# A change to a kernel

A Trainium2 kernel in Tile. Each change is traced through the code before it is run; then its result is given, and at the end why.

## The inputs

From the reference program:

~~~python
D_MODEL = 2048
BATCH = 1
SEQ = 256
DEPTH = 2
N_RET_HEADS = 8
RET_HEAD_DIM = 128
RET_WIDTH = N_RET_HEADS * RET_HEAD_DIM
N_MLA_HEADS = 8
MLA_NOPE_DIM = 128
MLA_ROPE_DIM = 64
MLA_QK_DIM = MLA_NOPE_DIM + MLA_ROPE_DIM
MLA_V_DIM = 128
MLA_Q_RANK = 512
MLA_KV_RANK = 512
MLA_WIDTH = N_MLA_HEADS * MLA_V_DIM
MIX_WIDTH_A = RET_WIDTH + MLA_WIDTH
SPLIT_A = (RET_WIDTH, 2 * RET_WIDTH, 3 * RET_WIDTH,
           3 * RET_WIDTH + MLA_Q_RANK,
           3 * RET_WIDTH + MLA_Q_RANK + MLA_KV_RANK,
           3 * RET_WIDTH + MLA_Q_RANK + MLA_KV_RANK + MLA_ROPE_DIM)
IN_WIDTH_A = SPLIT_A[-1] + MIX_WIDTH_A
CONV_WIDTH = D_MODEL
CONV_KERNEL = 31
IN_WIDTH_C = 3 * CONV_WIDTH
CHUNK = 128
Q_BLOCK = 128
ROPE_BASE = 10000.0
EPS = 1e-6
N_EVEN = (DEPTH + 1) // 2
N_ODD = DEPTH // 2
kernel_name = 'hybrid_retention_mla_conformer'
_drawn_inputs = setup_inputs
def setup_inputs(seed: int = 0) -> dict:
    key = jax.random.key(seed)
    ks = jax.random.split(key, 24)
    f32 = jnp.float32
    def nrm(k, shape, scale):
        return jax.random.normal(k, shape, f32) * scale
    def gain(k, shape):
        return 1.0 + 0.02 * jax.random.normal(k, shape, f32)
    x = jax.random.normal(ks[0], (BATCH, SEQ, D_MODEL), f32)
    offs = jax.random.randint(ks[1], (BATCH, 1), 0, 1024, dtype=jnp.int32)
    positions = offs + jnp.arange(SEQ, dtype=jnp.int32)[None, :]
    E, O = N_EVEN, N_ODD
    return {
        'x': x,
        'positions': positions,
        'a_norm_g': gain(ks[2], (E, D_MODEL)),
        'a_w_in': nrm(ks[3], (E, D_MODEL, IN_WIDTH_A), D_MODEL ** -0.5),
        'a_q_a_norm_g': gain(ks[4], (E, MLA_Q_RANK)),
        'a_w_q_b': nrm(ks[5], (E, MLA_Q_RANK, N_MLA_HEADS * MLA_QK_DIM), MLA_Q_RANK ** -0.5),
        'a_kv_a_norm_g': gain(ks[6], (E, MLA_KV_RANK)),
        'a_w_kv_b': nrm(ks[7], (E, MLA_KV_RANK, N_MLA_HEADS * (MLA_NOPE_DIM + MLA_V_DIM)), MLA_KV_RANK ** -0.5),
        'a_q_norm_g': gain(ks[8], (E, MLA_QK_DIM)),
        'a_k_norm_g': gain(ks[9], (E, MLA_QK_DIM)),
        'a_ret_norm_g': gain(ks[10], (E, RET_WIDTH)),
        'a_w_out': nrm(ks[11], (E, MIX_WIDTH_A, D_MODEL), MIX_WIDTH_A ** -0.5),
        'c_norm_g': gain(ks[12], (O, D_MODEL)),
        'c_w_in': nrm(ks[13], (O, D_MODEL, IN_WIDTH_C), D_MODEL ** -0.5),
        'c_conv_w': nrm(ks[14], (O, CONV_KERNEL, CONV_WIDTH), CONV_KERNEL ** -0.5),
        'c_conv_b': 0.02 * jax.random.normal(ks[15], (O, CONV_WIDTH), f32),
        'c_ln_g': gain(ks[16], (O, CONV_WIDTH)),
        'c_ln_b': 0.02 * jax.random.normal(ks[17], (O, CONV_WIDTH), f32),
        'c_w_out': nrm(ks[18], (O, CONV_WIDTH, D_MODEL), CONV_WIDTH ** -0.5),
    }
def setup_inputs(seed=0):
    import zlib
    import numpy as np
    out = dict(_drawn_inputs(seed))
    spreads = {}
    factors = {'a_norm_g': 3.225,
     'a_q_a_norm_g': 8.0,
     'a_kv_a_norm_g': 8.0,
     'a_q_norm_g': 8.0,
     'a_k_norm_g': 8.0,
     'a_ret_norm_g': 20.629,
     'c_norm_g': 6.096,
     'c_conv_b': 11.728,
     'c_ln_g': 26.868,
     'c_ln_b': 26.642}
    for name, (base, spread) in spreads.items():
        noise = np.random.default_rng([zlib.crc32(name.encode()), seed]).standard_normal(out[name].shape)
        drawn = base * np.exp(spread * noise) if base else spread * noise
        out[name] = __import__('jax').numpy.asarray(drawn.astype(out[name].dtype))
    for name, factor in factors.items():
        out[name] = (out[name] * factor).astype(out[name].dtype)
    return out
~~~

## The kernel

This version passes the check below. Parts that the changes do not touch are left out, as marked.

~~~python
from contextlib import ExitStack
import concourse.bass as bass
import concourse.bacc as bacc
import concourse.tile as tile
from concourse import mybir
F32 = mybir.dt.float32
F32R = mybir.dt.float32r
I32 = mybir.dt.int32
AF = mybir.ActivationFunctionType
ALU = mybir.AluOpType
AX = mybir.AxisListType
PSUM = bass.MemoryType.PSUM
P = 128
T = 256
D = 2048
KT = D // P
EPS = 1e-6
HEADS = 8
RKS = 4
NOPE = 128
ROPE = 64
QK = NOPE + ROPE
# ... lines 23 to 29 stand in the diff
C1 = 6.28125
C2 = 0.0019340515136718750
C3 = TWO_PI - C1 - C2
HALF_PI = 1.5707963267948966
PI_LO = 3.1415925
CA = dict(g=0, invp=16, sgn=17, inv=18)
CA_N = 18 + 32
CB = dict(qa=0, kva=4, ret=8, qn=16, kn=17, cg=18, cb=34, lg=50, lb=66, qr=82, kr=146, cw=210)
CB_1 = 210
CB_N = CB_1 + KT * TAPS
def body(ctx, tc, a):
    nc = tc.nc
    act = nc.scalar.activation
    V = nc.vector
    G = nc.gpsimd
    wpool = ctx.enter_context(tc.tile_pool(name="wpool", bufs=1))
    spool = ctx.enter_context(tc.tile_pool(name="spool", bufs=1))
    cpool = ctx.enter_context(tc.tile_pool(name="cpool", bufs=1))
    tpool = ctx.enter_context(tc.tile_pool(name="tpool", bufs=6))
    mpool = ctx.enter_context(tc.tile_pool(name="mpool", bufs=2))
    psm = ctx.enter_context(tc.tile_pool(name="psm", bufs=4, space=PSUM))
    psx = ctx.enter_context(tc.tile_pool(name="psx", bufs=4, space=PSUM))
    uid = [0]
    def nm(s):
        uid[0] += 1
        return f"{s}_{uid[0]}"
    def slot(i, dt=F32):
        return spool.tile([P, 2048], dt, tag=f"s{i}", name=nm(f"s{i}"))
    def tmp():
        return tpool.tile([P, 512], F32, tag="t", name=nm("t"))
    def small(n=16):
        return mpool.tile([P, n], F32, tag=f"m{n}", name=nm("m"), bufs=12)
    def mmps():
        return psm.tile([P, 512], F32, tag="mm", name=nm("mm"))
    def auxps():
        return psx.tile([P, 512], F32, tag="aux", name=nm("aux"))
    def ts(out, in0, s1, s2, op0, op1, eng=None):
        (eng or V).tensor_scalar(out=out, in0=in0, scalar1=s1, scalar2=s2, op0=op0, op1=op1)
    def tt(out, in0, in1, op, eng=None):
        (eng or V).tensor_tensor(out=out, in0=in0, in1=in1, op=op)
    def stt(out, in0, s, in1, op0, op1):
        V.scalar_tensor_tensor(out=out, in0=in0, scalar=s, in1=in1, op0=op0, op1=op1)
    def two(ap):
        return ap.rearrange("p (a t) -> p a t", a=2)
    def both(ap, n=2):
        return ap.unsqueeze(1).broadcast_to((ap.shape[0], n, ap.shape[1]))
    clock = [0]
    due = []
# ... lines 78 to 83 stand in the diff
            conv_on[0]()
        while True:
            ready = [e for e in due if e[0] <= clock[0] and e[2] is not None]
            if not ready:
                return
# ... lines 89 to 102 stand in the diff
            self.units.append((ap, eng))
            return len(self.units) - 1
        def dma_to(self, u):
            while self.dma_n < min(u + 1, len(self.units)):
# ... lines 107 to 114 stand in the diff
            u, h = divmod(i, 2)
            n = self.units[u][0].shape[1] // 2
            return u, h, n
        def hi_to(self, j):
            while self.hi_n < min(j + 1, 2 * len(self.units)):
                u, h, n = self.part(self.hi_n)
                if h == 0:
                    self.dma_to(u + 2)
                hi = wpool.tile([P, n], F32R, tag="whi", name=nm("whi"), bufs=5)
                act(hi[:, :], self.raw[u][:, h * n:(h + 1) * n], AF.Copy)
                self.hi[self.hi_n] = hi
                self.hi_n += 1
        def lo_to(self, j):
            while self.lo_n < min(j + 1, 2 * len(self.units)):
                u, h, n = self.part(self.lo_n)
                lo = wpool.tile([P, n], F32R, tag="wlo", name=nm("wlo"), bufs=4)
                tt(lo[:, :], self.raw[u][:, h * n:(h + 1) * n], self.hi[self.lo_n][:, :].bitcast(F32),
                   ALU.subtract, self.units[u][1])
                self.lo[self.lo_n] = lo
                self.lo_n += 1
# ... lines 135 to 140 left out
    st = Stream()
# ... lines 142 to 144 left out
        mm(ps, lh, rh, start=start, stop=False, skip_group_check=True)
        mm(ps, lh, rl, start=False, stop=False, skip_group_check=True)
        mm(ps, ll, rh, start=False, stop=stop, skip_group_check=True)
    def rs_chain(out, src, dim):
        n = out.shape[1]
        pn = out.shape[0]
        def t():
            return tmp()[:pn, :n] if n > 16 else small()[:pn, :n]
        v = t()
        ts(v, src, 1.0 / dim, EPS, ALU.mult, ALU.add)
        y = t()
        act(y, v, AF.Ln)
        act(y, y, AF.Exp, scale=-0.5)
        q = t()
        stt(q, y, -0.5, y, ALU.mult, ALU.mult)
        tt(q, q, v, ALU.mult)
        stt(out, q, 1.5, y, ALU.add, ALU.mult)
    u_cq = [st.add(a["w_first"][u], V) for u in range(8)]
    u_ckv = [st.add(a["w_in"][i], V) for i in range(4)]
    u_rv = [[st.add(a["w_rv"][2 * c + h], V) for h in range(2)] for c in range(4)]
    u_qk, u_b = {}, {}
    for h in range(HEADS):
        u_qk[h] = [st.add(a["w_in"][4 + 2 * h + i], V) for i in range(2)]
        if h < 7:
            u_b[h] = st.add(a["w_qb"][h] if h < 3 else a["w_kvb"][(2, 3, 0, 1)[h - 3]], V)
    u_gate = [st.add(a["w_in"][20 + i], V) for i in range(16)]
    u_out = [st.add(a["w_out"][i], V) for i in range(16)]
    u_ab = [st.add(a["c_in"][i], G) for i in range(32)]
    u_cg = [st.add(a["c_in"][32 + i], G) for i in range(16)]
    u_co1 = [st.add(a["c_out1"][i], G) for i in range(8)]
    u_co2 = [st.add(a["c_out2"][i], G) for i in range(8)]
    ca = cpool.tile([P, CA_N], F32, name="ca")
    cb = cpool.tile([P, CB_N], F32, name="cb")
    ident = cpool.tile([P, P], F32, name="ident")
    amask = cpool.tile([P, T], F32, name="amask")
    ones = cpool.tile([P, P], F32, name="ones")
    posi = slot(11, I32)
    G.memset(ones[:, :], 1.0)
    nc.sync.dma_start(ca[:, :], a["ca"])
    xr = [slot(0), slot(1)]
    xh = [slot(2, F32R), slot(3, F32R)]
# ... lines 186 to 198 stand in the diff
            act(kk(xh, k), kk(xr, k), AF.Copy, scale=g)
            stt(kk(xl, k), kk(xr, k), g, kk(xh, k).bitcast(F32), ALU.mult, ALU.subtract)
    sq = slot(6)
    for q in range(8):
        xq = xr[q // 4][:, (q % 4) * 512:(q % 4 + 1) * 512]
        if q == 0:
            tt(sq[:, 0:512], xq, xq, ALU.mult, G)
        else:
# ... lines 207 to 213 stand in the diff
    def token_cols(dst, acc, dim):
        ps = auxps()
        for t in range(2):
            nc.tensor.matmul(ps[:, t:t + 1], acc[:, t * P:(t + 1) * P], ones[:, 0:1], start=True, stop=True)
        rs_chain(dst, ps[:, 0:2], dim)
    def bcast_rs(dst, acc, dim):
        n = dst.shape[1]
        ps = auxps()
        nc.tensor.matmul(ps[:, :n], ones[:, :], acc, start=True, stop=True)
        rs_chain(dst, ps[:, :n], dim)
    def kgroup(units, ncols, nk, rhs, hook=None):
        banks = [mmps() for _ in range(ncols // 2)]
        total = len(units) * nk
        k = 0
        for u in units:
            for h in range(2):
                hi, lo = st.half(u, h)
                for i in range(nk // 2):
                    if hook:
                        hook(k)
                    for c in range(ncols):
                        o = (i * ncols + c) * P
                        mm3(banks[c // 2][:, (c % 2) * T:(c % 2 + 1) * T],
# ... lines 237 to 239 left out
        return banks
    def col(ps, u, rhs):
        for h in range(2):
            hi, lo = st.half(u, h)
# ... lines 244 to 246 left out
    def pair(us, rhs):
        ps = mmps()
        for c in range(2):
            col(ps[:, c * T:(c + 1) * T], us[c], rhs)
        return ps
    def xrhs(k):
        return kk(xh, k), kk(xl, k)
    ch = slot(7, F32R)
    cl = slot(8, F32R)
    rc = cpool.tile([P, 4], F32, name="rc")
    cosR, sinR = e0[:, 0:T], e0[:, T:2 * T]
    rt = e0[:, 512:1024].rearrange("p (w t s d) -> p w t s d", w=2, t=2, s=2)
    krope = e0[:, 1024:1152].rearrange("p (t d) -> p t d", t=2)
    kbase = e0[:, 1152:1280].rearrange("p (t d) -> p t d", t=2)
    x_split(0)
    st.hi_to(1)
    st.lo_to(1)
    x_split(1)
    st.hi_to(3)
    st.lo_to(2)
    def first_hook(k):
        if k % 2 == 0 and k // 2 + 2 < 8:
            x_split(k // 2 + 2)
    cq = kgroup(u_cq, 4, 2, xrhs, first_hook)
    craw = []
# ... lines 272 to 316 stand in the diff
            g = cb[:, CB["qr"] + 64 * w:CB["qr"] + 64 * w + 64]
            for t in range(2):
                c32, s32 = cos[:, T + 32 * t:T + 32 * t + 32], sin[:, T + 32 * t:T + 32 * t + 32]
# ... lines 320 to 338 stand in the diff
        for uh in range(2):
            for h in range(2):
                hi, lo = st.half(u_rv[c][uh], h)
                for i in range(4):
                    k = uh * 8 + h * 4 + i
                    w = slice(i * RVC, (i + 1) * RVC)
                    rh, rl = xrhs(k)
                    for t in range(2):
                        tk = slice(t * P, (t + 1) * P)
                        mm3(pst[t][:, :RVC], (rh[:, tk], rl[:, tk]), (hi[:, w], lo[:, w]), k == 0, k == KT - 1)
        for t in range(2):
            n = RVC if c < 3 else 208
            act(vret[:, t * 1024 + c * RVC:t * 1024 + c * RVC + n], pst[t][:, 0:n], AF.Copy, scale=Rt[:, t:t + 1])
            if c == 3:
                act(krope[:, t, :], pst[t][:, 208:272], AF.Copy, scale=Rt[:, t:t + 1])
    ksq = cpool.tile([P, 2], F32, name="ksq")
    for t in range(2):
        m = tmp()
        act(m[:, 128:192], krope[:, t, :], AF.Square, accum_out=ksq[:, t:t + 1])
        tt(m[:, 0:64], krope[:, t, :], rt[:, 1, t, 0, :], ALU.mult)
        tt(m[:, 64:96], krope[:, t, 32:64], rt[:, 1, t, 1, 0:32], ALU.mult)
        tt(m[:, 96:128], krope[:, t, 0:32], rt[:, 1, t, 1, 32:64], ALU.mult)
        tt(kbase[:, t, :], m[:, 0:64], m[:, 64:128], ALU.add)
    retn = slot(13)
    ring = slot(1)
    def ret_rope(h, ps):
        m1 = ring[:, (h % 2) * 512:(h % 2) * 512 + 512]
        m2 = tmp()
        tt(two(m1), two(ps[:, :]), both(cosR), ALU.mult)
        tt(two(m2[64:128, :]), two(ps[0:64, :]), both(sinR[0:64, :]), ALU.mult)
        tt(two(m2[0:64, :]), two(ps[64:128, :]), both(sinR[64:128, :]), ALU.mult)
        tt(m1, m1, m2[:, :], ALU.add)
        return m1
    def ret_scores(h, m1):
        sps = auxps()
# ... lines 374 to 376 left out
        tt(s[:, 0:T], sps[:, 0:T], dmask[:, h * T:(h + 1) * T], ALU.mult)
        tt(s[:, T:T + P], sps[:, T:T + P], dmask[:, h * T:h * T + P], ALU.mult)
        later(2, lambda: ret_out(h, s))
    rbank = [None]
    def ret_out(h, s):
        if h % 2 == 0:
            rbank[0] = auxps()
# ... lines 384 to 387 left out
        if h % 2 == 1:
            sqr = tmp()
            act(sqr[:, :], rps[:, :], AF.Square)
            later(1, lambda: ret_norm(h - 1, rps, sqr))
    def ret_norm(h0, rps, sqr):
        rr = tmp()
        bcast_rs(rr[:, :], sqr[:, :], P)
        for i in range(2):
            h = h0 + i
            stt(retn[:, h * T:(h + 1) * T], rps[:, i * T:(i + 1) * T], cb[:, CB["ret"] + h:CB["ret"] + h + 1],
                rr[:, i * T:(i + 1) * T], ALU.mult, ALU.mult)
    vm = slot(11)
    qkr = slot(12)
    qT = slot(14)
    kT = []
    rT = slot(6)
    def bproj(u, base):
        pst = [mmps(), mmps()]
        for h in range(2):
            hi, lo = st.half(u, h)
            for i in range(2):
                k = 2 * h + i
                w = slice(i * 512, (i + 1) * 512)
                for t in range(2):
                    sl = slice(base + k * T + t * P, base + k * T + (t + 1) * P)
                    mm3(pst[t][:, :], (ch[:, sl], cl[:, sl]), (hi[:, w], lo[:, w]), k == 0, k == 3)
        return pst
    def evac_tok(dst, off, pst, which):
        for t in range(2):
            o = t * 1024 + off if which != 2 else t * 512
            r = rc[:, 2 * (which == 1) + t:2 * (which == 1) + t + 1]
# ... lines 419 to 446 stand in the diff
            b3 = m2[:, :].rearrange("p (h d) -> p h d", h=8)
            tt(a3, o3, both(rt[:, 0, t, 0, :], 8), ALU.mult)
# ... lines 449 to 456 stand in the diff
            for t in range(2):
                o = t * 1024 + (2 * hp + i) * P
                nc.tensor.transpose(ps[:, i * T + t * P:i * T + (t + 1) * P], nope[:, o:o + P], ident[:, :])
        act(dst[:, hp * 512:(hp + 1) * 512], ps[:, :], AF.Copy, scale=cb[:, CB["qn"] + which:CB["qn"] + which + 1])
    def transpose_rope(which, pp):
        ps = auxps()
        for i in range(2):
            for t in range(2):
# ... lines 465 to 473 stand in the diff
            later(lag + 2, lambda pp=pp: transpose_rope(which, pp))
    nope = slot(0)
    for h in range(HEADS):
        m1 = ret_rope(h, pair(u_qk[h], xrhs))
        later(4, lambda h=h, m1=m1: ret_scores(h, m1))
        if h < 3:
            pst = bproj(u_b[h], 0)
            if h < 2:
# ... lines 482 to 488 stand in the diff
                evac_tok(vm, (h - 3) * 512, pst, 1)
            else:
                if h == 5:
                    nope = slot(0)
# ... lines 493 to 499 stand in the diff
        sps = auxps()
        rb = (h % 2) * 64
        ro = (h // 2) * T
        qn = qT[:, h * T:(h + 1) * T]
        kn = kT[0][:, h * T:(h + 1) * T]
        qr = rT[rb:rb + 64, ro:ro + T]
        kr = rT[rb:rb + 64, 1024 + ro:1024 + ro + T]
        mm = nc.tensor.matmul
        mm(sps[:, 0:P], qn[:, 0:P], kn[:, 0:P], start=True, stop=False)
        mm(sps[:, 0:P], qr[:, 0:P], kr[:, 0:P], start=False, stop=True)
        mm(sps[:, P:384], qn[:, P:T], kn, start=True, stop=False)
        mm(sps[:, P:384], qr[:, P:T], kr, start=False, stop=True)
        s = asl[0][:, (h % 3) * 384:(h % 3 + 1) * 384]
        mx = small()
        cols = [(0, P), (P, 384)]
        for t in range(2):
            c0, c1 = cols[t]
            V.tensor_tensor_reduce(out=s[:, c0:c1], in0=sps[:, c0:c1], in1=amask[:, T - (c1 - c0):T], scale=1.0, scalar=-3.0e38,
                                   op0=ALU.add, op1=ALU.max, accum_out=mx[:, t:t + 1])
        V.tensor_scalar(out=mx[:, 2:4], in0=mx[:, 0:2], scalar1=-SCALE, scalar2=None, op0=ALU.mult)
        for t in range(2):
            c0, c1 = cols[t]
            act(s[:, c0:c1], s[:, c0:c1], AF.Exp, bias=mx[:, 2 + t:3 + t], scale=SCALE, accum_out=mx[:, 4 + t:5 + t])
        later(1, lambda: att_scale(h, s, mx, cols))
    def att_scale(h, s, mx, cols):
        V.reciprocal(mx[:, 6:8], mx[:, 4:6])
        for t in range(2):
            c0, c1 = cols[t]
            V.tensor_scalar(out=s[:, c0:c1], in0=s[:, c0:c1], scalar1=mx[:, 6 + t:7 + t], scalar2=None, op0=ALU.mult)
        later(2, lambda: att_transpose(h, s))
    def att_transpose(h, s):
        pt = auxps()
        for i in range(3):
            nc.tensor.transpose(pt[:, i * P:(i + 1) * P], s[:, i * P:(i + 1) * P], ident[:, :])
        pT = asl[0][:, 1152 + (h % 2) * 384:1152 + (h % 2 + 1) * 384]
        act(pT, pt[:, 0:384], AF.Copy)
        later(1, lambda: att_out(h, pT))
    def att_out(h, pT):
        ops = auxps()
        nc.tensor.matmul(ops[:, 0:T], vm[:, h * P:(h + 1) * P], pT[:, 0:T], start=True, stop=False)
        nc.tensor.matmul(ops[:, P:T], vm[:, 1024 + h * P:1024 + (h + 1) * P], pT[:, T:384], start=False, stop=True)
# ... lines 541 to 586 stand in the diff
    yl = [slot(4, F32R), slot(5, F32R)]
    nh = [slot(6, F32R), slot(1, F32R)]
    nl = []
    e1 = cpool.tile([P, 1280], F32, tag="e", name="e1")
    acc = e1[:, 0:512]
    R1 = cpool.tile([P, T], F32, tag="R", name="R1")
    def cg(k):
        return cb[:, CB["cg"] + k:CB["cg"] + k + 1]
    for j in range(8):
        ps = pair(u_out[2 * j:2 * j + 2], mrhs)
        o = (j % 4) * 512
        xs = x1[j // 4][:, o:o + 512]
        tt(xs, ps[:, :], xs, ALU.add)
        for i in range(2):
            k = 2 * j + i
            act(kk(yh, k), kk(x1, k), AF.Copy, scale=cg(k))
            stt(kk(yl, k), kk(x1, k), cg(k), kk(yh, k).bitcast(F32), ALU.mult, ALU.subtract)
        if j == 0:
            act(acc, xs, AF.Square)
        else:
            m = tmp()
            act(m[:, :], xs, AF.Square)
            tt(acc, acc, m[:, :], ALU.add)
    tt(acc[:, 0:T], acc[:, 0:T], acc[:, T:512], ALU.add)
# ... lines 611 to 625 stand in the diff
        return kk(nh, k), kk(nl, k)
    UP = TAPS - 1 + T
    upt = [slot(13), slot(9), slot(10)]
    def upad(c, lo, n):
        o = (c % 7) * UP + lo
        return upt[c // 7][:, o:o + n]
# ... lines 632 to 647 stand in the diff
    def ds(q):
# ... lines 649 to 673 stand in the diff
        tt(s2[:, 0:T], s2[:, 0:T], s2[:, T:512], ALU.add)
        later(2, norm_conv)
    def norm_conv():
        lps = auxps()
        nc.tensor.matmul(lps[:, 0:T], ones[:, :], s1[:, 0:T], start=True, stop=True)
        nc.tensor.matmul(lps[:, T:512], ones[:, :], s2[:, 0:T], start=True, stop=True)
        mu = tmp()
        V.tensor_scalar(out=mu[:, 0:T], in0=lps[:, 0:T], scalar1=1.0 / D, scalar2=None, op0=ALU.mult)
        m = tmp()
        tt(m[:, 0:T], mu[:, 0:T], mu[:, 0:T], ALU.mult)
        stt(m[:, 0:T], m[:, 0:T], -float(D), lps[:, T:512], ALU.mult, ALU.add)
        ls = cpool.tile([P, T], F32, tag="R", name="ls")
        rs_chain(ls[:, :], m[:, 0:T], D)
        zh.extend([slot(4, F32R), slot(5, F32R)])
        zl.extend([slot(9, F32R), slot(10, F32R)])
        for j in range(8):
            z_todo.append(lambda j=j: z_pair(j, mu, ls))
        z_run()
    gates = [0]
    z_todo = []
    def z_run():
        while z_todo and 8 - len(z_todo) < gates[0]:
            z_todo.pop(0)()
    def z_pair(j, mu, ls):
        o = (j % 4) * 512
        d = ds(j)
        tt(two(d), two(d), both(mu[:, 0:T]), ALU.subtract)
        tt(two(d), two(d), both(ls[:, :]), ALU.mult)
        for i in range(2):
            k = 2 * j + i
            act(kk(dd, k), kk(dd, k), AF.Silu, bias=cb[:, CB["lb"] + k:CB["lb"] + k + 1],
                scale=cb[:, CB["lg"] + k:CB["lg"] + k + 1])
# ... lines 706 to 725 stand in the diff
        act(sg[:, T:512], sg[:, T:512], AF.Sigmoid)
        tt(upad(c, TAPS - 1, T), sg[:, 0:T], sg[:, T:512], ALU.mult)
        conv_add(c)
    def glu(c, ps):
        sg = tmp()
        act(sg[:, 0:T], ps[:, T:512], AF.Sigmoid)
        def f():
            tt(upad(c, TAPS - 1, T), ps[:, 0:T], sg[:, 0:T], ALU.mult)
# ... lines 734 to 756 stand in the diff
    for j in range(8):
        ps = pair(u_cg[2 * j:2 * j + 2], nrhs)
        o = (j % 4) * 512
# ... lines 760 to 768 stand in the diff
        for i in range(n):
            w = 512 // n
            o = (j % 4) * 512 + i * w
            xs = x1[j // 4][:, o:o + w]
            tt(xs, ps[:, i * w:(i + 1) * w], xs, ALU.add)
            nc.sync.dma_start(a["out"][:, j * 512 + i * w:j * 512 + (i + 1) * w], xs)
    banks = kgroup(u_co1, 8, 2, zrhs)
    for j in range(4):
        store(j, banks[j], 1)
    for c in range(8):
        ps = mmps()
        col(ps[:, 0:T], u_co2[c], zrhs)
        xs = x1[1][:, c * T:(c + 1) * T]
        tt(xs, ps[:, 0:T], xs, ALU.add)
        nc.sync.dma_start(a["out"][:, 2048 + c * T:2048 + (c + 1) * T], xs)
def layout(i):
    import numpy as np
    f = np.float32
    A = lambda n: np.asarray(i[n])
    o = {}
# ... lines 789 to 801 left out
    pos = A("positions")[0]
    o["pos"] = np.concatenate([np.broadcast_to(pos[None, :], (P, T)), pos.reshape(2, P).T], 1)
    w = A("a_w_in")[0]
    rq, rk, rv, cq, ckv, kr, gate = np.split(w, [1024, 2048, 3072, 3584, 4096, 4160], axis=1)
    o["w_first"] = kmaj(cq, 2)
    qk = np.stack([rq.reshape(D, HEADS, P), rk.reshape(D, HEADS, P)], 2).reshape(D, -1)
    o["w_in"] = colt(np.concatenate([ckv, qk, gate], 1))
    o["w_rv"] = chunks(np.concatenate([rv, kr], 1), RVC).reshape(4, P, 2, -1).transpose(0, 2, 1, 3).reshape(8, P, -1)
    qb = A("a_w_q_b")[0].reshape(512, HEADS, QK)
    qb = np.concatenate([qb[:, :, :NOPE].reshape(512, -1), qb[:, :, NOPE:].reshape(512, -1)], 1)
    o["w_qb"] = chunks(qb, 512).reshape(3, P, -1)
    kvb = A("a_w_kv_b")[0].reshape(512, HEADS, 2 * P)
# ... lines 814 to 817 left out
    ca_, cb_, cg_ = np.split(cw, 3, axis=1)
# ... lines 819 to 832 left out
    cwt = A("c_conv_w")[0].T.reshape(KT, P, TAPS).transpose(1, 0, 2).reshape(P, -1)
    o["cb"] = np.concatenate([feat(A("a_q_a_norm_g")[0]), feat(A("a_kv_a_norm_g")[0]), feat(A("a_ret_norm_g")[0]),
                              qn[:P, None], kn[:P, None], feat(A("c_norm_g")[0]), feat(A("c_conv_b")[0]),
                              feat(A("c_ln_g")[0]), feat(A("c_ln_b")[0]), rows(qn[P:]), rows(kn[P:]), cwt], 1)
    o["ident"] = np.eye(P, dtype=f)
    tri = np.where(np.arange(P)[None, :] <= np.arange(P)[:, None], 0.0, -1e30).astype(f)
    o["amask"] = np.concatenate([np.zeros((P, P), f), tri], 1)
    lg = np.log1p(-(2.0 ** (-5.0 - np.arange(HEADS))))
    rel = (np.arange(T)[None, :] - np.arange(P)[:, None]).astype(np.float64)
    dm = np.where(rel >= 0, np.exp(lg[:, None, None] * np.maximum(rel, 0.0)[None]), 0.0) * P ** -0.5
    o["dmask"] = dm.transpose(1, 0, 2).reshape(P, -1).astype(f)
# ... lines 844 to 863 left out
~~~

## The check

Each version is built for the chip and then run in the instruction-level simulator with its race detector on. The run must end, and the outputs must be finite and agree with the reference within bounds. A version can fail by a data race, a semaphore race, a deadlock, NaN or inf, wrong values, a read of memory that it has not written, or a refusal by the build. The simulator fills memory that was never written with NaN and refuses most reads of bytes that still belong to an earlier tile. Tile gives a tile its slot at its first write; tiles of one tag take their slots in the order in which the code first writes them, while other ready work may be reordered; a deadlock over slots is found when the kernel is built.

## Change 1, to the kernel above

~~~diff
--- before.py
+++ after.py
@@ -23,7 +23,8 @@
 SCALE = QK ** -0.5
 TAPS = 31
 RVC = 272
-TAP_RATE = 6.4
+TAP_US = 0.4
+TICK_US = 2.6
 ENG = {mybir.EngineType.PE, mybir.EngineType.Activation, mybir.EngineType.DVE}
 MAGIC = 12582912.0
 TWO_PI = 6.283185307179586
@@ -78,6 +79,7 @@
     def later(n, fn):
         due.append((clock[0] + n, len(due), fn))
     conv_on = [None]
+    lanes = [[], []]
     def tick():
         clock[0] += 1
         if conv_on[0]:
@@ -89,14 +91,18 @@
             e = min(ready, key=lambda e: e[:2])
             due[e[1]] = (e[0], e[1], None)
             e[2]()
+    def seq(start, steps, per=1):
+        for i, f in enumerate(steps):
+            later(start + i // per, f)
     def flush():
-        while any(e[2] is not None for e in due):
+        while any(e[2] is not None for e in due) or any(lanes):
             tick()
     class Stream:
         def __init__(self):
             self.units = []
             self.raw = {}
             self.hi = {}
+            self.before = {}
             self.lo = {}
             self.dma_n = self.hi_n = self.lo_n = 0
         def add(self, ap, eng):
@@ -107,8 +113,14 @@
                 i = self.dma_n
                 ap = self.units[i][0]
                 n = ap.shape[1]
+                for f in self.before.get(i, ()):
+                    f()
                 r = wpool.tile([P, n], F32, tag="raw", name=nm("raw"), bufs=3)
-                nc.sync.dma_start(r[:, :], ap)
+                if i == 0:
+                    nc.sync.dma_start(r[:, 0:n // 2], ap[:, 0:n // 2])
+                    nc.sync.dma_start(r[:, n // 2:n], ap[:, n // 2:n])
+                else:
+                    nc.sync.dma_start(r[:, :], ap)
                 self.raw[i] = r
                 self.dma_n += 1
         def part(self, i):
@@ -186,13 +198,27 @@
     xl = [slot(4, F32R), slot(5, F32R)]
     def kk(tiles, k):
         return tiles[k // 8][:, (k % 8) * T:(k % 8 + 1) * T]
+    dmask = slot(10)
+    def x_load(q):
+        nc.sync.dma_start(xr[q // 4][:, (q % 4) * 512:(q % 4 + 1) * 512], a["x"][:, q * 512:(q + 1) * 512])
+    def consts(what):
+        if what == 0:
+            nc.sync.dma_start(posi[:, 0:T + 2], a["pos"])
+            nc.sync.dma_start(cb[:, 0:CB_1], a["cb"][:, 0:CB_1])
+        elif what == 1:
+            nc.sync.dma_start(dmask[:, :], a["dmask"])
+        elif what == 2:
+            nc.sync.dma_start(ident[:, :], a["ident"])
+            nc.sync.dma_start(amask[:, :], a["amask"])
+        else:
+            nc.sync.dma_start(cb[:, CB_1:CB_N], a["cb"][:, CB_1:CB_N])
     for q in range(8):
-        nc.sync.dma_start(xr[q // 4][:, (q % 4) * 512:(q % 4 + 1) * 512], a["x"][:, q * 512:(q + 1) * 512])
-        if 0 < q < 4:
-            st.dma_to(q - 1)
-    dmask = slot(10)
-    G.dma_start(posi[:, 0:T + 2], a["pos"])
-    G.dma_start(cb[:, 0:CB_1], a["cb"][:, 0:CB_1])
+        st.before[u_cq[q]] = [lambda q=q: x_load(q)]
+    st.before[u_ckv[0]] = [lambda: consts(0)]
+    st.before[u_rv[2][0]] = [lambda: consts(1)]
+    st.before[u_rv[3][0]] = [lambda: consts(2)]
+    st.before[u_rv[3][1]] = [lambda: consts(3)]
+    nc.scalar.preload_act_table_set("silu_and_others")
     def x_split(q):
         for k in range(2 * q, 2 * q + 2):
             g = ca[:, k:k + 1]
@@ -207,7 +233,6 @@
             tt(sq[:, 512:1024], xq, xq, ALU.mult, G)
             tt(sq[:, 0:512], sq[:, 0:512], sq[:, 512:1024], ALU.add, G)
     tt(sq[:, 0:256], sq[:, 0:256], sq[:, 256:512], ALU.add, G)
-    G.dma_start(ident[:, :], a["ident"])
     R = cpool.tile([P, T], F32, tag="R", name="R")
     e0 = cpool.tile([P, 1280], F32, tag="e", name="e0")
     Rt = cpool.tile([P, 2], F32, name="Rt")
@@ -272,45 +297,57 @@
     def latent(banks, which):
         base = 1024 * which
         c = craw[0]
-        for b in range(2):
-            tt(two(c[:, base + 512 * b:base + 512 * b + 512]), two(banks[b][:, :]), both(R[:, :]), ALU.mult)
-        s = tmp()
-        s2 = tmp()
-        act(s[:, :], c[:, base:base + 512], AF.Square)
-        act(s2[:, :], c[:, base + 512:base + 1024], AF.Square)
-        tt(s[:, :], s[:, :], s2[:, :], ALU.add)
-        tt(s[:, 0:T], s[:, 0:T], s[:, T:512], ALU.add)
-        later(3, lambda: token_cols(rc[:, 2 * which:2 * which + 2], s, 512))
-        for i in range(4):
+        sums = []
+        def scale():
+            for b in range(2):
+                tt(two(c[:, base + 512 * b:base + 512 * b + 512]), two(banks[b][:, :]), both(R[:, :]), ALU.mult)
+        def squares():
+            s = tmp()
+            s2 = tmp()
+            act(s[:, :], c[:, base:base + 512], AF.Square)
+            act(s2[:, :], c[:, base + 512:base + 1024], AF.Square)
+            sums.extend([s, s2])
+        def add():
+            s, s2 = sums
+            tt(s[:, :], s[:, :], s2[:, :], ALU.add)
+            tt(s[:, 0:T], s[:, 0:T], s[:, T:512], ALU.add)
+        def split(i):
             g = cb[:, CB["qa"] + 4 * which + i:CB["qa"] + 4 * which + i + 1]
             sl = slice(base + i * T, base + (i + 1) * T)
             act(ch[:, sl], c[:, sl], AF.Copy, scale=g)
             stt(cl[:, sl], c[:, sl], g, ch[:, sl].bitcast(F32), ALU.mult, ALU.subtract)
-    def angles():
-        ang = slot(13)
+        steps = [scale, squares, add] + [lambda i=i: (split(i), split(i + 1)) for i in (0, 2)]
+        seq(0, steps)
+        later(6, lambda: token_cols(rc[:, 2 * which:2 * which + 2], sums[0], 512))
+    NA = T + 64
+    ang = slot(13)
+    n_ = ang[:, 2 * NA:4 * NA]
+    red = ang[:, 4 * NA:6 * NA]
+    def angle_a():
         posf = tmp()
         V.tensor_copy(posf[:, 0:T + 2], posi[:, 0:T + 2])
         V.tensor_scalar(out=ang[:, 0:T], in0=posf[:, 0:T], scalar1=ca[:, CA["invp"]:CA["invp"] + 1], scalar2=None, op0=ALU.mult)
         for t in range(2):
             V.tensor_scalar(out=ang[:, T + 32 * t:T + 32 * t + 32], in0=ca[:, CA["inv"]:CA["inv"] + 32],
                             scalar1=posf[:, T + t:T + t + 1], scalar2=None, op0=ALU.mult)
-        NA = T + 64
-        n_ = ang[:, 2 * NA:4 * NA]
-        red = ang[:, 4 * NA:6 * NA]
+    def angle_b():
         ts(n_[:, 0:NA], ang[:, 0:NA], 1.0 / TWO_PI, MAGIC, ALU.mult, ALU.add)
         ts(n_[:, NA:2 * NA], ang[:, 0:NA], 1.0 / TWO_PI, 0.25, ALU.mult, ALU.add)
         V.tensor_scalar(out=n_[:, NA:2 * NA], in0=n_[:, NA:2 * NA], scalar1=MAGIC, scalar2=None, op0=ALU.add)
         V.tensor_scalar(out=n_, in0=n_, scalar1=MAGIC, scalar2=None, op0=ALU.subtract)
+    def angle_c():
         for i in range(2):
             stt(red[:, i * NA:(i + 1) * NA], n_[:, i * NA:(i + 1) * NA], -C1, ang[:, 0:NA], ALU.mult, ALU.add)
+    def angle_d():
         stt(red, n_, -C2, red, ALU.mult, ALU.add)
         stt(red, n_, -C3, red, ALU.mult, ALU.add)
+    def angle_e():
         V.tensor_scalar(out=red[:, NA:2 * NA], in0=red[:, NA:2 * NA], scalar1=HALF_PI, scalar2=None, op0=ALU.add)
         ts(red, red, PI_LO, -PI_LO, ALU.min, ALU.max)
         act(red, red, AF.Sin)
         nc.scalar.preload_act_table_set("natural_log_exp_and_others")
-        return red[:, 0:NA], red[:, NA:2 * NA]
-    def rope_tables(sin, cos):
+    sin, cos = red[:, 0:NA], red[:, NA:2 * NA]
+    def rope_tables():
         tt(cosR, cos[:, 0:T], R[:, :], ALU.mult)
         stt(sinR, sin[:, 0:T], ca[:, CA["sgn"]:CA["sgn"] + 1], R[:, :], ALU.mult, ALU.mult)
         for w in range(2):
@@ -320,19 +357,16 @@
                 tt(two(rt[:, w, t, 0, :]), two(g), both(c32), ALU.mult)
                 stt(rt[:, w, t, 1, 0:32], g[:, 32:64], -1.0, s32, ALU.mult, ALU.mult)
                 tt(rt[:, w, t, 1, 32:64], g[:, 0:32], s32, ALU.mult)
-    sincos = angles()
     def norm_x():
         bcast_rs(R[:, :], sq[:, 0:T], D)
         token_cols(Rt[:, :], sq, D)
         craw.append(slot(6))
         latent(cq, 0)
-        rope_tables(*sincos)
     later(2, norm_x)
+    seq(12, [angle_a, angle_b, angle_c, angle_d, angle_e])
+    later(19, rope_tables)
     ckv = [pair(u_ckv[0:2], xrhs), pair(u_ckv[2:4], xrhs)]
     latent(ckv, 1)
-    G.dma_start(dmask[:, :], a["dmask"])
-    G.dma_start(amask[:, :], a["amask"])
-    G.dma_start(cb[:, CB_1:CB_N], a["cb"][:, CB_1:CB_N])
     vret = slot(9)
     for c in range(4):
         pst = [mmps(), mmps()]
@@ -419,28 +453,35 @@
             act(dst[:, o:o + 512], pst[t][:, :], AF.Copy, scale=r)
     def head_norm(which, t, nope):
         n0 = nope[:, t * 1024:(t + 1) * 1024]
+        out = qkr[:, 1024 * which + t * 512:1024 * which + (t + 1) * 512]
+        o3 = out.rearrange("p (h d) -> p h d", h=8)
         ssum = small()
-        for b in range(2):
-            m = tmp()
-            act(m[:, :], n0[:, b * 512:(b + 1) * 512], AF.Square)
-            V.tensor_reduce(out=ssum[:, 4 * b:4 * b + 4], in_=m[:, :].rearrange("p (h d) -> p h d", h=4), axis=AX.X, op=ALU.add)
-        if which == 0:
-            m = tmp()
-            act(m[:, :], qkr[:, t * 512:(t + 1) * 512], AF.Square)
-            V.tensor_reduce(out=ssum[:, 8:16], in_=m[:, :].rearrange("p (h d) -> p h d", h=8), axis=AX.X, op=ALU.add)
-            tt(ssum[:, 0:8], ssum[:, 0:8], ssum[:, 8:16], ALU.add)
-        else:
-            V.tensor_scalar(out=ssum[:, 0:8], in0=ssum[:, 0:8], scalar1=ksq[:, t:t + 1], scalar2=None, op0=ALU.add)
         r = small()
-        rs_chain(r[:, 0:8], ssum[:, 0:8], QK)
         def per_head(ap, n):
             return ap.unsqueeze(2).broadcast_to((P, 8, n))
-        n3 = n0.rearrange("p (h d) -> p h d", h=8)
-        tt(n3, n3, per_head(r[:, 0:8], NOPE), ALU.mult)
-        out = qkr[:, 1024 * which + t * 512:1024 * which + (t + 1) * 512]
-        o3 = out.rearrange("p (h d) -> p h d", h=8)
-        if which == 0:
-            tt(o3, o3, per_head(r[:, 0:8], ROPE), ALU.mult)
+        def sums():
+            for b in range(2):
+                m = tmp()
+                act(m[:, :], n0[:, b * 512:(b + 1) * 512], AF.Square)
+                V.tensor_reduce(out=ssum[:, 4 * b:4 * b + 4], in_=m[:, :].rearrange("p (h d) -> p h d", h=4), axis=AX.X, op=ALU.add)
+            if which == 0:
+                m = tmp()
+                act(m[:, :], out, AF.Square)
+                V.tensor_reduce(out=ssum[:, 8:16], in_=m[:, :].rearrange("p (h d) -> p h d", h=8), axis=AX.X, op=ALU.add)
+        def chain():
+            if which == 0:
+                tt(ssum[:, 0:8], ssum[:, 0:8], ssum[:, 8:16], ALU.add)
+            else:
+                V.tensor_scalar(out=ssum[:, 0:8], in0=ssum[:, 0:8], scalar1=ksq[:, t:t + 1], scalar2=None, op0=ALU.add)
+            rs_chain(r[:, 0:8], ssum[:, 0:8], QK)
+        def scale():
+            n3 = n0.rearrange("p (h d) -> p h d", h=8)
+            tt(n3, n3, per_head(r[:, 0:8], NOPE), ALU.mult)
+            if which == 0:
+                tt(o3, o3, per_head(r[:, 0:8], ROPE), ALU.mult)
+            else:
+                tt(o3, both(kbase[:, t, :], 8), per_head(r[:, 0:8], ROPE), ALU.mult)
+        def rotate():
             m1 = tmp()
             m2 = tmp()
             a3 = m1[:, :].rearrange("p (h d) -> p h d", h=8)
@@ -449,8 +490,7 @@
             tt(b3[:, :, 0:32], o3[:, :, 32:64], both(rt[:, 0, t, 1, 0:32], 8), ALU.mult)
             tt(b3[:, :, 32:64], o3[:, :, 0:32], both(rt[:, 0, t, 1, 32:64], 8), ALU.mult)
             tt(out, m1[:, :], m2[:, :], ALU.add)
-        else:
-            tt(o3, both(kbase[:, t, :], 8), per_head(r[:, 0:8], ROPE), ALU.mult)
+        return [sums, chain, scale] + ([rotate] if which == 0 else [])
     def transpose_nope(which, dst, nope, hp):
         ps = auxps()
         for i in range(2):
@@ -465,9 +505,10 @@
                 o = 1024 * which + t * 512 + (2 * pp + i) * P
                 nc.tensor.transpose(ps[:, i * T + t * P:i * T + (t + 1) * P], qkr[:, o:o + P], ident[:, :])
         act(rT[:, 1024 * which + pp * 512:1024 * which + (pp + 1) * 512], ps[:, :], AF.Copy)
-    def heads_to_features(which, dst, nope, lag):
-        for t in range(2):
-            head_norm(which, t, nope)
+    def heads_to_features(which, dst, nope):
+        steps = [f for t in range(2) for f in head_norm(which, t, nope)]
+        seq(1, steps)
+        lag = 2 + len(steps)
         for hp in range(4):
             later(lag + hp // 2, lambda hp=hp: transpose_nope(which, dst, nope, hp))
         for pp in range(2):
@@ -482,7 +523,7 @@
                 evac_tok(nope, h * 512, pst, 0)
             else:
                 evac_tok(qkr, 0, pst, 2)
-                heads_to_features(0, qT, nope, 5)
+                heads_to_features(0, qT, nope)
         elif h < 7:
             pst = bproj(u_b[h], 1024)
             if h < 5:
@@ -493,7 +534,7 @@
                 evac_tok(nope, (h - 5) * 512, pst, 1)
                 if h == 6:
                     kT.append(slot(7))
-                    heads_to_features(1, kT[0], nope, 5)
+                    heads_to_features(1, kT[0], nope)
     att = []
     asl = []
     def att_scores(h):
@@ -541,46 +582,53 @@
         if h == 0:
             att.append(slot(1))
         act(att[0][:, h * T:(h + 1) * T], ops[:, 0:T], AF.Copy)
+    ATT0 = 8
+    LAST = ATT0 + 2 * HEADS - 1
     def att_start():
         asl.append(slot(10))
         for h in range(HEADS):
             later(2 * h, lambda h=h: att_scores(h))
+        later(2 * HEADS - 1, mix_start)
         later(2 * HEADS + 3, att_end)
     gt = [slot(0), slot(8)]
     mh, ml, x1 = [], [], []
-    ready = [0, False]
+    state = dict(gates=0, limit=0, mixed=0)
+    def mix_start():
+        mh.append(slot(9, F32R))
+        ml.append(slot(12, F32R))
+        nc.scalar.preload_act_table_set("silu_and_others")
+        state["limit"] = 4
+        mix_next()
     def att_end():
-        mh.extend([slot(9, F32R), slot(10, F32R)])
-        ml.extend([slot(12, F32R), slot(7, F32R)])
+        mh.append(slot(10, F32R))
+        ml.append(slot(7, F32R))
         x1.extend([slot(14), slot(11)])
         for i in range(2):
             G.dma_start(x1[i][:, :], a["x"][:, i * 2048:(i + 1) * 2048])
-        nc.scalar.preload_act_table_set("silu_and_others")
-        ready[1] = True
-        mix_to(ready[0])
-    mixed = [0]
-    def mix_to(n):
-        while mixed[0] < n:
-            j = mixed[0]
-            mixed[0] += 1
-            src = retn if j < 4 else att[0]
-            o = (j % 4) * 512
-            m = tmp()
-            g = gt[j // 4][:, o:o + 512]
-            act(g, g, AF.Silu)
-            tt(m[:, :], src[:, o:o + 512], g, ALU.mult)
-            act(mh[j // 4][:, o:o + 512], m[:, :], AF.Copy)
-            tt(ml[j // 4][:, o:o + 512], m[:, :], mh[j // 4][:, o:o + 512].bitcast(F32), ALU.subtract)
-    later(7, att_start)
+        state["limit"] = 8
+    def mix_next():
+        j = state["mixed"]
+        if j < min(state["limit"], state["gates"]):
+            state["mixed"] += 1
+            mix(j)
+        if j < 7:
+            later(1, mix_next)
+    def mix(j):
+        src = retn if j < 4 else att[0]
+        o = (j % 4) * 512
+        m = tmp()
+        g = gt[j // 4][:, o:o + 512]
+        act(g, g, AF.Silu)
+        tt(m[:, :], src[:, o:o + 512], g, ALU.mult)
+        act(mh[j // 4][:, o:o + 512], m[:, :], AF.Copy)
+        tt(ml[j // 4][:, o:o + 512], m[:, :], mh[j // 4][:, o:o + 512].bitcast(F32), ALU.subtract)
+    later(ATT0, att_start)
     for j in range(8):
         ps = pair(u_gate[2 * j:2 * j + 2], xrhs)
         o = (j % 4) * 512
         tt(two(gt[j // 4][:, o:o + 512]), two(ps[:, :]), both(R[:, :]), ALU.mult)
-        ready[0] = j + 1
-        if ready[1]:
-            mix_to(j + 1)
+        state["gates"] = j + 1
     flush()
-    mix_to(8)
     def mrhs(k):
         return kk(mh, k), kk(ml, k)
     yh = [slot(2, F32R), slot(3, F32R)]
@@ -611,15 +659,17 @@
     def norm_x1():
         bcast_rs(R1[:, :], acc[:, 0:T], D)
         nl.extend([slot(12, F32R), slot(7, F32R)])
-        for j in range(8):
-            o = (j % 4) * 512
-            m = tmp()
-            tt(two(m[:, :]), two(x1[j // 4][:, o:o + 512]), both(R1[:, :]), ALU.mult)
-            for i in range(2):
-                k = 2 * j + i
-                mk = m[:, i * T:(i + 1) * T]
-                act(kk(nh, k), mk, AF.Copy, scale=cg(k))
-                stt(kk(nl, k), mk, cg(k), kk(nh, k).bitcast(F32), ALU.mult, ALU.subtract)
+        seq(1, [lambda j=j: norm_split(j) for j in range(8)], 2)
+    def norm_split(j):
+        o = (j % 4) * 512
+        m = tmp()
+        tt(two(m[:, :]), two(x1[j // 4][:, o:o + 512]), both(R1[:, :]), ALU.mult)
+        for i in range(2):
+            k = 2 * j + i
+            mk = m[:, i * T:(i + 1) * T]
+            act(kk(nh, k), mk, AF.Copy, scale=cg(k))
+            stt(kk(nl, k), mk, cg(k), kk(nh, k).bitcast(F32), ALU.mult, ALU.subtract)
+        spend(1.42)
     def yrhs(k):
         return kk(yh, k), kk(yl, k)
     def nrhs(k):
@@ -632,16 +682,32 @@
     for c in range(16):
         G.memset(upad(c, 0, TAPS - 1), 0.0)
     dd = [slot(0), slot(8)]
-    ops_q = []
-    def conv_ops(c, ps, o):
-        d = ps[:, o:o + T]
+    accs = {}
+    budget = [0.0]
+    def spend(us):
+        budget[0] -= us
+    def conv_ops(c):
+        p, i = divmod(c, 2)
         w = CB["cw"] + c * TAPS
+        def d():
+            return accs[p][:, i * T:(i + 1) * T]
         def init():
-            act(d, upad(c, TAPS - 1, T), AF.Identity, bias=cb[:, CB["cb"] + c:CB["cb"] + c + 1],
+            act(d(), upad(c, TAPS - 1, T), AF.Identity, bias=cb[:, CB["cb"] + c:CB["cb"] + c + 1],
                 scale=cb[:, w + TAPS - 1:w + TAPS])
         def tap(i):
-            return lambda: stt(d, upad(c, i, T), cb[:, w + i:w + i + 1], d, ALU.mult, ALU.add)
-        return [init] + [tap(i) for i in range(TAPS - 1)]
+            return lambda: stt(d(), upad(c, i, T), cb[:, w + i:w + i + 1], d(), ALU.mult, ALU.add)
+        return [init] + [tap(i) for i in range(TAPS - 1)] + ([lambda: conv_fin(p)] if i else [])
+    turn = [0]
+    def drain():
+        while budget[0] > 0 and any(lanes):
+            k = turn[0] if lanes[turn[0]] else 1 - turn[0]
+            turn[0] = 1 - k
+            op = lanes[k].pop(0)
+            op()
+            spend(TAP_US)
+    def pace():
+        budget[0] = min(budget[0] + TICK_US, TICK_US)
+        drain()
     K = e1[:, 1024:1280]
     s1 = e1[:, 0:512]
     s2 = e1[:, 512:1024]
@@ -649,25 +715,34 @@
         return dd[q // 4][:, (q % 4) * 512:(q % 4) * 512 + 512]
     def centre(q, src):
         tt(two(ds(q)), two(src), both(K), ALU.subtract)
+        spend(0.62)
+        later(2, lambda: centre_sq(q))
+    def centre_sq(q):
         if q == 0:
-            V.tensor_copy(s1, ds(q))
             act(s2, ds(q), AF.Square)
+            later(1, lambda: V.tensor_copy(s1, ds(q)))
         else:
             m = tmp()
             act(m[:, :], ds(q), AF.Square)
-            tt(s1, s1, ds(q), ALU.add)
-            tt(s2, s2, m[:, :], ALU.add)
+            later(1, lambda: centre_add(q, m))
+    def centre_add(q, m):
+        tt(s1, s1, ds(q), ALU.add)
+        tt(s2, s2, m[:, :], ALU.add)
+        spend(1.24)
+        if q == 7:
+            norm_sums()
     def shift():
         m = tmp()
         tt(m[:, :], ds(0), ds(1), ALU.add)
         tt(m[:, 0:T], m[:, 0:T], m[:, T:512], ALU.add)
+        spend(0.97)
         def f():
             kps = auxps()
             nc.tensor.matmul(kps[:, 0:T], ones[:, :], m[:, 0:T], start=True, stop=True)
             V.tensor_scalar(out=K, in0=kps[:, 0:T], scalar1=1.0 / 512, scalar2=None, op0=ALU.mult)
             centre(0, ds(0))
             centre(1, ds(1))
-        later(2, f)
+        later(3, f)
     zh, zl = [], []
     def norm_sums():
         tt(s1[:, 0:T], s1[:, 0:T], s1[:, T:512], ALU.add)
@@ -706,20 +781,14 @@
         tt(d, d, cgt[j // 4][:, o:o + 512], ALU.mult)
         act(zh[j // 4][:, o:o + 512], d, AF.Copy)
         tt(zl[j // 4][:, o:o + 512], d, zh[j // 4][:, o:o + 512].bitcast(F32), ALU.subtract)
-    def conv_fin(p, ps):
-        def f():
-            if p < 2:
-                act(ds(p), ps[:, :], AF.Copy)
-                if p == 1:
-                    shift()
-            else:
-                centre(p, ps[:, :])
-                if p == 7:
-                    later(0, norm_sums)
-        return f
-    def drain(n):
-        for _ in range(min(n, len(ops_q))):
-            ops_q.pop(0)()
+    def conv_fin(p):
+        ps = accs[p]
+        if p < 2:
+            later(1, lambda: act(ds(p), ps[:, :], AF.Copy))
+            if p == 1:
+                later(2, shift)
+        else:
+            centre(p, ps[:, :])
     def glu_late(c, ps):
         sg = tmp()
         tt(two(sg[:, :]), two(ps[:, :]), both(R1[:, :]), ALU.mult)
@@ -734,23 +803,16 @@
             conv_add(c)
         later(1, f)
     def conv_add(c):
-        if c % 2 == 1:
-            cps = auxps()
-            for z in zip(conv_ops(c - 1, cps, 0), conv_ops(c, cps, T)):
-                ops_q.extend(z)
-            ops_q.append(conv_fin(c // 2, cps))
+        if c % 2 == 0:
+            accs[c // 2] = auxps()
+        lanes[c % 2].extend(conv_ops(c))
+        spend(0.36)
     later(2, norm_x1)
-    owed = [0.0]
-    def pace():
-        owed[0] = owed[0] + TAP_RATE if ops_q else 0.0
-        n = int(owed[0])
-        owed[0] -= n
-        drain(n)
     conv_on[0] = pace
     for c in range(16):
         ps = pair(u_ab[2 * c:2 * c + 2], yrhs if c < 2 else nrhs)
         if c < 2:
-            later(2, lambda c=c, ps=ps: glu_late(c, ps))
+            later(2 - c, lambda c=c, ps=ps: glu_late(c, ps))
         else:
             glu(c, ps)
     cgt = [slot(2), slot(3)]
@@ -760,9 +822,8 @@
         act(cgt[j // 4][:, o:o + 512], ps[:, :], AF.Silu)
         gates[0] = j + 1
         z_run()
+    flush()
     conv_on[0] = None
-    drain(len(ops_q))
-    flush()
     def zrhs(k):
         return kk(zh, k), kk(zl, k)
     def store(j, ps, n):
~~~

### Trace

1. The diff, hunk by hunk.
 - Constants: `TAP_RATE` goes; `TAP_US` and `TICK_US` come.
 - `lanes` (two lists), `seq` (puts steps on `later`), and `flush`, which now also waits on `lanes`.
 - `Stream.before`: a dict of functions run inside `dma_to` just before unit i's DMA. Unit 0's raw tile `[P, n]` is loaded in two halves.
 - Loads: the eight x DMAs into `xr` (tags s0, s1) move from a direct loop into `st.before[u_cq[q]]`; `posi`, `cb`, `dmask`, `ident` and `amask` move to other units. The direct `st.dma_to(q - 1)` calls go. A table preload is added.
 - `G.dma_start(ident...)` is removed.
 - `latent` is cut into steps; angles are cut into steps at +12 to +16; `rope_tables` is at +19; `ang = slot(13)`.
 - `head_norm` returns steps; `heads_to_features` computes its own lag.
 - Mixing: `mix_start` (s9, s12), `att_end` (s10, s7), `mix_next`.
 - `norm_x1` is split two per tick.
 - Convolution: two lanes, `accs` in tag aux, a time budget, and the `centre` steps are deferred.
 - Tail: `flush()` comes before `conv_on[0] = None`.

2. Stream and x loads. `xr = [slot(0), slot(1)]` creates two tiles with no bytes written. Formerly the loop itself issued `nc.sync.dma_start(xr[q // 4][...], a["x"][...])` for q = 0..7. Now the loop body is only `st.before[u_cq[q]] = [lambda q=q: x_load(q)]`, which stores a closure. The write happens where `dma_to` reaches unit q and runs `for f in self.before.get(i, ()): f()`. Question: which call of `dma_to` comes first in the code? The printed callers are `hi_to`, at `self.dma_to(u + 2)` when h == 0, and formerly the x loop, whose call is removed. `st.add` only appends. So nothing loads until the first `hi_to` or `half`.

3. Where is `xr` first read? After `def x_split` (a definition only) the code runs `sq = slot(6)` and `for q in range(8)`, with `xq = xr[q // 4][:, (q % 4) * 512:(q % 4 + 1) * 512]`. At q = 0 it executes `tt(sq[:, 0:512], xq, xq, ALU.mult, G)` on xr[0] columns 0 to 511. At q = 4 it executes `tt(sq[:, 512:1024], xq, xq, ALU.mult, G)` on xr[1] columns 0 to 511. At q = 7 it reads xr[1] columns 1536 to 2047. These statements run straight away at trace time, not through `later`.

4. Could an unseen line load x in between? The load hunk covers old lines 186 to 198, old lines 199 to 206 are printed, and the next hunk starts at 207, so the stretch is contiguous. The left-out lines 135 to 140 are the end of class `Stream`, before any unit exists, and 142 to 144 open `mm3`. Units are added on printed lines, and none of those calls a load. Between `xr = ...` and the square loop no line writes `xr`. All eight squares therefore read tiles that nothing has written.

5. Is it rescued by dependency tracking? Dependencies come from accesses in code order. A read placed before the write becomes a write-after-read: the later x DMA must wait for the square, not the square for the DMA. The tile has not had its first write either, so at the read it has no slot of its own. The order is fixed by the code and holds on every schedule.

6. The same test on `x_split(0)`. Its call stands before `st.hi_to(1)`. It executes `act(kk(xh, k), kk(xr, k), AF.Copy, scale=g)` for k = 0, 1, on xr[0] columns 0 to 511. `hi_to(1)` comes next, and its part (0, 0) calls `dma_to(2)`, which runs x_load(0), (1), (2). So x_split(0) also reads before the write. x_split(1) comes after `hi_to(1)`, so x_load(1) precedes it. There are two separate places with the same fault, the first on GpSimd and the second on ScalarE.

7. Constants. `ca` is still loaded directly. `consts(0)` goes with unit 8, reached from the high half of unit 6, inside the `cq` group. `cb` is first read in `split`, after `norm_x`, and `posi` in `angle_a`; both come after unit 8. `ident` and `amask` go with unit 18, ahead of the transposes in the head loop. No new fault here.

8. Tick arithmetic, if `half` ticks once (its body is left out; 2.6 us per tick against 24 matmuls of 256 columns agrees with that). Take the end of `cq` as tick 16. `norm_x` runs at 18 and fills `R`, `Rt` and `craw` before `latent(ckv, 1)` at 24. The angle steps run at 28 to 32 and `rope_tables` at 35. The 16 halves of `u_rv` end at 40, and `kbase` reads `rt` after that. `ang` (s13) has its last read at 35, ahead of `retn`'s first write.

9. PSUM banks of tag mm: `cq` holds two and the two `ckv` pairs hold two. `scale` for `cq` runs at 18, before the first `pst` of the rv loop is written at 25. `scale` for `ckv` runs at 25, before c = 1 needs banks at about 29. With 4 buffers this closes.

10. Unit 0 in two DMAs: columns 0 to n/2 and n/2 to n cover the raw tile exactly once.

11. Mixing: `mix_start` writes s9 at 15 ticks after `att_start`, past the last `ret_out` reader of `vret`. s12 (`qkr`) is last read by `transpose_rope`, whose results the scores use earlier. s10 and s7 wait for `att_end`, at +19. The last `att_out` is at 14 + 1 + 2 + 1 = 18, so `att[0]` and `asl` are done.

12. Convolution: even c takes the aux tile, odd c adds to it, and `conv_fin` sits last in lane 1. The lanes alternate, so lane 0's taps for that pair may trail by about one; `centre` on p ≥ 2 then depends on how `turn` and the lane lengths fall. This was not followed to the end; it lies far downstream of step 3.

13. Weighing. Steps 3 and 6 are certain on every schedule and are met at the start of the kernel; everything else is later or closes. The first failure should be the GpSimd square reading `xr[0]` before any x DMA has been traced. Its form is a read of memory never written. A complaint raised already at build time over a tile without a slot would describe the same fault.

Verdict before the run: it reads memory that it has not written, or goes out of bounds (chance of passing: 3 in 100).

### Result

The version read memory that it had not written, or went out of bounds.

~~~text
RuntimeError: Attempt to read data for sbuf tensor s0_2_86 (id: 12) accessed memory that's uninitialized
~~~

## Trying a fix

Steps 3 and 6 found it: `s0_2` in the message is `xr[0]`, the second name `nm` gives. Squares must follow each load, and three units must load before `x_split(0)`. Likewise, `mix_next` at j = 7 meets seven gates and never re-arms, leaving `mh[1]` partly unwritten.

~~~diff
--- before.py
+++ after.py
@@ -221,4 +221,5 @@
     nc.scalar.preload_act_table_set("silu_and_others")
     def x_split(q):
+        x_square(q)
         for k in range(2 * q, 2 * q + 2):
             g = ca[:, k:k + 1]
@@ -226,5 +227,5 @@
             stt(kk(xl, k), kk(xr, k), g, kk(xh, k).bitcast(F32), ALU.mult, ALU.subtract)
     sq = slot(6)
-    for q in range(8):
+    def x_square(q):
         xq = xr[q // 4][:, (q % 4) * 512:(q % 4 + 1) * 512]
         if q == 0:
@@ -233,5 +234,6 @@
             tt(sq[:, 512:1024], xq, xq, ALU.mult, G)
             tt(sq[:, 0:512], sq[:, 0:512], sq[:, 512:1024], ALU.add, G)
-    tt(sq[:, 0:256], sq[:, 0:256], sq[:, 256:512], ALU.add, G)
+        if q == 7:
+            tt(sq[:, 0:256], sq[:, 0:256], sq[:, 256:512], ALU.add, G)
     R = cpool.tile([P, T], F32, tag="R", name="R")
     e0 = cpool.tile([P, 1280], F32, tag="e", name="e0")
@@ -284,4 +286,5 @@
     krope = e0[:, 1024:1152].rearrange("p (t d) -> p t d", t=2)
     kbase = e0[:, 1152:1280].rearrange("p (t d) -> p t d", t=2)
+    st.dma_to(2)
     x_split(0)
     st.hi_to(1)
@@ -612,5 +615,5 @@
             state["mixed"] += 1
             mix(j)
-        if j < 7:
+        if state["mixed"] < 8:
             later(1, mix_next)
     def mix(j):
~~~

Three raw units fit the three buffers, and each later `x_split(u + 2)` follows the high half that loads that quarter. The fold at q = 7 precedes `norm_x`. Re-arming until eight mixes ends inside `flush`. The remaining risk is a slot wait or an ordering slip in the many deferred steps, notably `gt[0]` beside the last `nope` transposes, and the left-out body of `half`. A pass is more likely than not. Chance of passing: 72 in 100.

The patched version passed the check.

The run confirms that loads now stand before every read of `xr`; the patched version was not run on a chip. This cures the fault and keeps the loads tied to the stream. "three units must load before `x_split(0)`" is false: `x_load(0)`, run for unit 0, is enough. "meets seven gates" rests on one tick per `half`, whose body is left out, and no run tested the `mix_next` hunk alone.

## Why change 1 failed

The deciding rule is that a dependency follows the order in which accesses are traced, so a load traced after its reader cannot feed it. Before the change, the direct x loop stood ahead of the squares and of `x_split(0)`.

A chip would be harmed (not run): by the code, stale bytes would enter `sq`, hence `R` and `Rt`, and also the first slices of `xh` and `xl`.

The trace in hindsight. Steps 2 to 4 decided it and hold: the stored closures, the absent `dma_to` call, and the squares traced at once.

The second place, in step 6, was real in the failing version; the patched version removes it with `st.dma_to(2)` before `x_split(0)`. Step 4 rested on left-out lines for the end of `Stream`, and step 8 on the unprinted body of `half`, which it said.

Step 12 stayed open; the first result does not reach it, but the patched version keeps those lines and passed in the simulator. Step 11 did not test `if j < 7:` in `mix_next`: on step 8's one tick per half, j likely reaches 7 while `state["gates"]` is 7, and `mix(7)` then never runs. The patched version tests `state["mixed"] < 8` there, which keeps rescheduling until all eight have run; no run shows this fault by itself, and the message is not about it.

To carry over. When direct loads become callbacks tied to a stream, find the first call that fires each callback and check that it is traced before every reader of the bytes it loads, including helper work such as a sum of squares.
